# A change to a kernel

A Trainium2 kernel in Tile. Each change is traced through the code before it is run; then its result is given, and at the end why.

## The inputs

From the reference program:

~~~python
D_MODEL = 2048
BATCH = 1
SEQ = 256
DEPTH = 2
CONV_DIM = D_MODEL // 2
CONV_WIDTH = 31
NSA_HEADS = 16
NSA_HEAD_DIM = 64
NSA_KV_HEADS = 4
NSA_GROUP = NSA_HEADS // NSA_KV_HEADS
N_BRANCH = 3
CMP_LEN = 32
CMP_STRIDE = 16
CMP_HIDDEN = 2 * NSA_HEAD_DIM
SEL_LEN = 64
SEL_TOPK = 16
WINDOW = 512
Q_BLOCK = 128
FORCE_BONUS = 1e3
NEG_INF = -1e30
POOL_WINDOWS = (2, 4, 8, 16)
POOL_GROUPS = len(POOL_WINDOWS)
POOL_DIM = D_MODEL // POOL_GROUPS
D_FF = 4 * D_MODEL
EPS = 1e-6
Q_COLS = NSA_HEADS * NSA_HEAD_DIM
KV_COLS = NSA_KV_HEADS * NSA_HEAD_DIM
GATE_COLS = NSA_HEADS * N_BRANCH
IN_COLS = 2 * CONV_DIM + Q_COLS + 2 * N_BRANCH * KV_COLS + GATE_COLS
N_EVEN = (DEPTH + 1) // 2
N_ODD = DEPTH // 2
kernel_name = "hybrid_conv_nsa_pool_block"
_drawn_inputs = setup_inputs
def setup_inputs(seed: int = 0) -> dict:
    key = jax.random.key(seed)
    ks = jax.random.split(key, 24)
    nrm = lambda k, shape, s: jax.random.normal(k, shape, jnp.float32) * s
    dh = NSA_HEAD_DIM
    return {
        "x": nrm(ks[0], (BATCH, SEQ, D_MODEL), 1.0),
        "mix_norm": 1.0 + nrm(ks[1], (DEPTH, D_MODEL), 0.02),
        "mlp_norm": 1.0 + nrm(ks[2], (DEPTH, D_MODEL), 0.02),
        "w_mlp_in": nrm(ks[3], (DEPTH, D_MODEL, D_FF), D_MODEL ** -0.5),
        "w_mlp_out": nrm(ks[4], (DEPTH, D_FF, D_MODEL), D_FF ** -0.5),
        "w_in": nrm(ks[5], (N_EVEN, D_MODEL, IN_COLS), D_MODEL ** -0.5),
        "w_out": nrm(ks[6], (N_EVEN, D_MODEL, D_MODEL), D_MODEL ** -0.5),
        "conv_w": nrm(ks[7], (N_EVEN, CONV_WIDTH, CONV_DIM), CONV_WIDTH ** -0.5),
        "conv_b": nrm(ks[8], (N_EVEN, CONV_DIM), 0.01),
        "conv_ln_g": 1.0 + nrm(ks[9], (N_EVEN, CONV_DIM), 0.02),
        "conv_ln_b": nrm(ks[10], (N_EVEN, CONV_DIM), 0.01),
        "cmp_pos_k": nrm(ks[11], (N_EVEN, CMP_LEN, dh), 0.1),
        "cmp_pos_v": nrm(ks[12], (N_EVEN, CMP_LEN, dh), 0.1),
        "cmp_k_w1": nrm(ks[13], (N_EVEN, CMP_LEN * dh, CMP_HIDDEN), (CMP_LEN * dh) ** -0.5),
        "cmp_k_w2": nrm(ks[14], (N_EVEN, CMP_HIDDEN, dh), CMP_HIDDEN ** -0.5),
        "cmp_v_w1": nrm(ks[15], (N_EVEN, CMP_LEN * dh, CMP_HIDDEN), (CMP_LEN * dh) ** -0.5),
        "cmp_v_w2": nrm(ks[16], (N_EVEN, CMP_HIDDEN, dh), CMP_HIDDEN ** -0.5),
        "pool_w": nrm(ks[17], (N_ODD, POOL_GROUPS, POOL_DIM, POOL_DIM), POOL_DIM ** -0.5),
        "pool_scale": 1.0 + nrm(ks[18], (N_ODD, D_MODEL), 0.02),
        "final_norm": 1.0 + nrm(ks[19], (D_MODEL,), 0.02),
    }
def setup_inputs(seed=0):
    import zlib
    import numpy as np
    out = dict(_drawn_inputs(seed))
    spreads = {}
    factors = {'mix_norm': 3.814,
     'conv_b': 20.045,
     'conv_ln_g': 22.73,
     'conv_ln_b': 52.198,
     'cmp_pos_k': 8.0,
     'pool_scale': 17.466,
     'final_norm': 8.496,
     'mlp_norm': 7.187,
     'cmp_pos_v': 7.582}
    for name, (base, spread) in spreads.items():
        noise = np.random.default_rng([zlib.crc32(name.encode()), seed]).standard_normal(out[name].shape)
        drawn = base * np.exp(spread * noise) if base else spread * noise
        out[name] = __import__('jax').numpy.asarray(drawn.astype(out[name].dtype))
    for name, factor in factors.items():
        out[name] = (out[name] * factor).astype(out[name].dtype)
    return out
~~~

## The kernel

This version passes the check below. Parts that the changes do not touch are left out, as marked.

~~~python
from contextlib import ExitStack
import numpy as np
import concourse.bass as bass
import concourse.tile as tile
from concourse import mybir
from concourse._compat import with_exitstack
F32 = mybir.dt.float32
F32R = mybir.dt.float32r
AF = mybir.ActivationFunctionType
ALU = mybir.AluOpType
AX = mybir.AxisListType.X
PSUM = bass.MemoryType.PSUM
P = 128
S = 256
D = 2048
FF = 8192
KT = D // P
CONV = 1024
CW = 31
HEADS = 16
DH = 64
NCMP = 15
EPS = 1e-6
NEG = -1e30
AHEAD_DMA = 2
AHEAD_SPLIT = 2
RAW_BUFS = 3
PLAIN = 3
WARM = 4
RHO, SLACK = 0.9, 2.0
W_BUFS = 3
LAST_TAP = (1, 0)
DENSE = 8
O_ORDER = ((0, 0), (1, 0), (0, 1), (1, 1), (2, 0), (2, 1), (3, 0), (3, 1))
V_MIX0, V_MIX1, V_MLP0, V_MLP1, V_CB, V_LNG, V_LNB, V_PK, V_PV, V_PS, V_GF = 0, 16, 32, 48, 64, 72, 80, 88, 104, 120, 136
POOL_W = (2, 4, 8, 16)
class Meter:
    def __init__(self, engine):
        self.engine, self.t = engine, 0.0
    def __getattr__(self, name):
        fn = getattr(self.engine, name)
        def call(*args, **kw):
            n = max(int(np.prod(x.shape[1:])) for x in args if hasattr(x, "shape"))
            self.t += 0.06 + n / 960 + (0.06 if name == "scalar_tensor_tensor" else 0)
            return fn(*args, **kw)
        return call
class Weights:
    def __init__(self, nc, vector, pool, src, n):
        self.vector = vector
        self.nc, self.pool, self.src, self.n = nc, pool, src, n
        self.raw, self.parts = {}, {}
        self.loaded = self.split = self.used = 0
        self.done, self.cut, self.lead, self.work, self.hold = 0.0, 2, 0, self.pieces(), True
    def load(self, pieces=1):
        t = self.pool.tile([P, D], F32, tag="raw", bufs=RAW_BUFS, name="wraw")
        n = D // pieces
        for i in range(pieces):
            self.nc.sync.dma_start(t[:, i * n:(i + 1) * n], self.src[self.loaded, :, i * n:(i + 1) * n])
            yield
        self.raw[self.loaded] = t
        self.loaded += 1
    def load_to(self, k):
        while self.loaded <= min(k, self.n - 1):
            for _ in self.load():
                pass
    def pieces(self):
        nc = self.nc
        while self.split < self.n:
            if self.split >= PLAIN:
                raw = self.raw.pop(self.split)
                hi = self.pool.tile([P, D], F32R, tag="whi", bufs=W_BUFS, name="whi")
                lo = self.pool.tile([P, D], F32R, tag="wlo", bufs=W_BUFS, name="wlo")
                self.parts[self.split] = (hi, lo)
                cut = self.cut
                for h in range(cut):
                    c = slice(h * (D // cut), (h + 1) * (D // cut))
                    nc.scalar.activation(hi[:, c], raw[:, c], AF.Copy)
                    self.done = (h + 0.5) / cut
                    yield
                    self.vector.tensor_sub(lo[:, c], raw[:, c], hi[:, c].bitcast(F32))
                    self.done = (h + 1) / cut
                    if h < cut - 1:
                        yield
            self.split += 1
            self.done = 0.0
            yield
    def advance(self, k):
        while not self.hold and self.split < self.n and self.split + self.done < k:
            next(self.work)
    def quarter(self, q):
        self.advance(self.used + AHEAD_SPLIT - 1 + (q + 1) / 4)
    def next(self, k=4):
        u = self.used
        self.used += 1
        self.load_to(u + AHEAD_SPLIT + AHEAD_DMA)
        self.advance(u + AHEAD_SPLIT + self.lead)
        parts = (self.raw.pop(u),) if u < PLAIN else self.parts.pop(u)
        return [t.rearrange("p (k f) -> p k f", k=k) for t in parts]
@with_exitstack
def trunk(ctx: ExitStack, tc: tile.TileContext, a: dict, out: bass.AP, dump: dict | None = None):
# ... lines 101 to 103 left out
    const = ctx.enter_context(tc.tile_pool(name="const", bufs=1, side="left"))
    wpool = ctx.enter_context(tc.tile_pool(name="wpool", bufs=1, side="left"))
    act = ctx.enter_context(tc.tile_pool(name="act", bufs=1, side="left"))
    vector = Meter(nc.vector)
    pe = [0.0]
    def mm(out, w, x, **kw):
        n = int(np.prod(x.shape[1:]))
        pe[0] += max(4 * n / 2400, 0.214) if x.dtype == F32 else max(n / 2400 + 0.0025, 0.107)
        nc.tensor.matmul(out, w, x, **kw)
    W = Weights(nc, vector, wpool, a["ws"], a["ws"].shape[0])
    xraw = act.tile([P, KT, S], F32, tag="xr", bufs=1, name="xraw")
    vec = const.tile([P, a["vec"].shape[1]], F32, name="vec")
    nc.scalar.dma_start(vec, a["vec"])
    first = W.load(4)
    for j in range(4):
        nc.sync.dma_start(xraw[:, 4 * j:4 * j + 4], a["xT"][:, 4 * j:4 * j + 4])
        next(first)
    for _ in first:
        pass
    W.load_to(RAW_BUFS - 1)
    ident = const.tile([P, P], F32, name="ident")
    nc.scalar.dma_start(ident, a["ident"])
    identr = const.tile([P, P], F32R, name="identr")
    neg_half = const.tile([P, 2], F32, name="neg_half")
    vector.memset(neg_half, -0.5)
    onesm = const.tile([P, P], F32, name="onesm")
    vector.memset(onesm, 1.0 / CONV)
    def rms(ss, scale=1.0 / D):
        ms = const.tile([P, 2], F32, tag="ms", bufs=2, name="ms")
        vector.tensor_scalar(ms, ss, scale, EPS, op0=ALU.mult, op1=ALU.add)
        r = const.tile([P, 2], F32, tag="r", bufs=2, name="r")
        nc.gpsimd.tensor_tensor(r, ms, neg_half, op=ALU.pow)
        return r
    def transpose(out, src):
        n = src.shape[0]
        pe[0] += 0.218
        nc.tensor.transpose(out, src, ident[0:n, 0:n])
    def split_evac(hi, lo, src):
        nc.scalar.activation(hi, src, AF.Copy)
        vector.tensor_sub(lo, src, hi.bitcast(F32))
    xT = [None] * 4
    x = None
    def split_x_tiles(dts, g0):
        for dt in dts:
            if dt % 4 == 0:
                xT[dt // 4] = act.tile([P, 4, 512], F32R, tag="xT", bufs=4, name="xT")
            nc.scalar.activation(xT[dt // 4][:, dt % 4, 0:256], x[:, dt], AF.Copy, scale=vec[:, g0 + dt:g0 + dt + 1])
        for dt in dts:
            t = xT[dt // 4][:, dt % 4]
            vector.scalar_tensor_tensor(t[:, 256:512], x[:, dt], vec[:, g0 + dt:g0 + dt + 1], t[:, 0:256].bitcast(F32),
                                        op0=ALU.mult, op1=ALU.subtract)
    with ExitStack() as mx:
        mix = mx.enter_context(tc.tile_pool(name="mix", bufs=1, side="right", reuse_waits="tile"))
        ps1 = mx.enter_context(ExitStack())
        ps = ps1.enter_context(tc.tile_pool(name="ps1", bufs=1, space=PSUM, reuse_waits="tile"))
        def acc1(n=256, dt=F32):
            return ps.tile([P, 512], dt, tag="acc", bufs=8, name="acc")[:, 0:n]
        zeros = mix.tile([P, 512], F32, tag="p", bufs=3, name="zeros")
        vector.memset(zeros, 0.0)
        for _ in range(WARM):
            mm(acc1(512), onesm, zeros, start=True, stop=True)
        def token_sum(src, out):
            for tok in range(2):
                mm(out[:, tok:tok + 1], src[:, tok * P:(tok + 1) * P], onesm[:, 0:1], start=(tok == 0), stop=True,
                   skip_group_check=True)
        def to_rows(src, t, out):
            for tok in range(2):
                transpose(t[:, tok * P:(tok + 1) * P], src[:, tok:tok + 1].to_broadcast([P, P]))
            nc.scalar.activation(out, t, AF.Copy)
        x32 = [mix.tile([P, 8, S], F32, tag="q8", bufs=2, name="x32") for _ in range(2)]
        sqt = mix.tile([P, 2, 4, S], F32, tag="e8", bufs=1, name="sq", padded_shape=[P, 2, 5, S])
        sq = [sqt[:, i] for i in range(2)]
        for j in range(4):
            xj = xraw[:, 4 * j:4 * j + 4]
            for dt in range(4 * j, 4 * j + 4):
                nc.scalar.activation(x32[j // 2][:, dt % 8], xraw[:, dt], AF.Copy,
                                     scale=vec[:, V_MIX0 + dt:V_MIX0 + dt + 1])
            vector.tensor_mul(sq[min(j, 1)], xj, xj)
# ... lines 182 to 186 left out
        r0 = const.tile([P, 2], F32, name="r0")
        rbc = mix.tile([P, S], F32, name="rbc")
        pss = acc1(2)
        def start_steps():
            yield lambda: (token_sum(sq[0][:, 0], pss), vector.tensor_copy(r0, rms(pss, CONV / D)))
            yield lambda: (to_rows(r0, acc1(), rbc), split_x())
        def split_x():
            lo = []
            for j in range(4):
                xn = xraw[:, 4 * j:4 * j + 4]
                vector.tensor_tensor(xn, x32[j // 2][:, 4 * (j % 2):4 * (j % 2) + 4],
                                        rbc[:, None].to_broadcast([P, 4, 256]), op=ALU.mult)
                t = act.tile([P, 4, 512], F32R, tag="xT", bufs=4, name="xT")
                nc.scalar.activation(t[:, :, 0:256], xn, AF.Copy)
                lo.append(lambda t=t, xn=xn: vector.tensor_sub(t[:, :, 256:512], xn, t[:, :, 0:256].bitcast(F32)))
                if j:
                    lo.pop(0)()
                xT[j] = t
            lo.pop(0)()
            W.hold = False
        cw = const.tile([P, 8, CW], F32, name="cw")
        nc.scalar.dma_start(cw, a["cw"])
        conv = None
        steps = [lambda: None] * 4 + list(start_steps())
        def pump(all=False):
            nonlocal conv
            while conv is not None and (all or vector.t < RHO * pe[0] + SLACK):
                what = next(conv, "end")
                if what == "end":
                    conv = None
                elif what == "wait":
                    return
        def beside(q):
            W.quarter(q)
            pump()
            if steps:
                steps.pop(0)()
        ln_steps = []
        def unit_cols(acc):
            w = W.next(16)
            for u in range(4):
                X = xT[u]
                for k in range(4):
                    kk_ = 4 * u + k
                    st, sp = kk_ == 0, kk_ == 15
                    if len(w) == 1:
                        mm(acc, w[0][:, kk_], x32[kk_ // 8][:, kk_ % 8], start=st, stop=sp)
                    else:
                        hi, lo = w
                        mm(acc, hi[:, kk_], X[:, k, 0:256], start=st, stop=False)
                        mm(acc, hi[:, kk_], X[:, k, 256:512], start=False, stop=False)
                        mm(acc, lo[:, kk_], X[:, k, 0:256], start=False, stop=sp)
                beside(u)
        def mm3_toks(acc, X, k, hi, lo, tok, first, last):
            xh, xl = X[:, k, tok * P:(tok + 1) * P], X[:, k, 256 + tok * P:256 + (tok + 1) * P]
            mm(acc, xh, hi, start=first, stop=False)
            mm(acc, xh, lo, start=False, stop=False)
            mm(acc, xl, hi, start=False, stop=last)
        csum = mix.tile([P, S], F32, name="csum")
        def conv_ops():
            for c0 in range(0, 8, 2):
                while c0 + 1 >= conv_ready:
                    yield "wait"
                for j in range(CW):
                    for ct in (c0, c0 + 1):
                        o, w = cacc[:, ct], cw[:, ct, j:j + 1]
                        if j == 0:
                            vector.tensor_scalar(o, cin[:, ct, 0:256], w, vec[:, V_CB + ct:V_CB + ct + 1],
                                                    op0=ALU.mult, op1=ALU.add)
                        else:
                            vector.scalar_tensor_tensor(o, cin[:, ct, j:j + 256], w, o, op0=ALU.mult, op1=ALU.add)
                        yield
                if c0 == 0:
                    vector.tensor_add(csum, cacc[:, 0], cacc[:, 1])
                else:
                    for ct in (c0, c0 + 1):
                        vector.tensor_add(csum, csum, cacc[:, ct])
                        yield
        conv = conv_ops()
        def glu(g, late_g, a, late_a, out):
            sg = mix.tile([P, 256], F32, tag="row", bufs=4, name="sg")
            if late_g:
                vector.tensor_mul(sg, g, rbc)
            nc.scalar.activation(sg, sg if late_g else g, AF.Sigmoid)
            if late_a:
                vector.tensor_mul(sg, sg, rbc)
            vector.tensor_mul(out, a, sg)
        conv_ready = 0
        for ct in range(8):
            g, a_ = acc1(), acc1()
            late = [W.used + i < PLAIN for i in range(2)]
            unit_cols(g)
            unit_cols(a_)
            if ct == 0:
                ctile = act.tile([P, 8 * 286 + 8 * 256], F32, tag="xr", bufs=1, name="ctile")
                cin = ctile[:, 0:8 * 286].rearrange("p (c t) -> p c t", c=8)
                cacc = ctile[:, 8 * 286:].rearrange("p (c t) -> p c t", c=8)
                nc.gpsimd.memset(cin[:, :, 0:30], 0.0)
            glu(g, late[0], a_, late[1], cin[:, ct, 30:286])
            conv_ready = ct + 1
        w1 = []
        for i in range(2):
            t = mix.tile([P, KT, P], F32, tag="q8", bufs=2, name="w1")
            nc.gpsimd.dma_start(t, a["cmp_w1"][i])
            w1.append(t)
        w2 = const.tile([P, 2, P], F32, name="w2")
        nc.gpsimd.dma_start(w2, a["cmp_w2"])
        wgl = []
        for i in range(2):
            t = mix.tile([P, 512], F32, tag="tt", bufs=3, name="wgl")[:, 0:384]
            nc.gpsimd.dma_start(t, a["wgl"][:, i * 384:(i + 1) * 384])
            wgl.append(t.rearrange("p (k f) -> p k f", k=8))
        kk = mix.tile([P, 2, 5, 256], F32, tag="e8", bufs=1, name="kk")
# ... lines 300 to 302 left out
        for pr in range(2):
            for i in range(2):
                acc = acc1()
                unit_cols(acc)
                for s in range(2):
                    src = acc[64 * s:64 * s + 64]
                    nc.scalar.activation(kk[0:64, pr, 2 * i + s], src, AF.Copy)
                    nc.scalar.activation(kk[64:128, pr, 2 * i + s, 0:255], src[:, 1:256], AF.Copy)
        kk2 = mix.tile([P, 2, 2, 2, 256], F32R, name="kk2")
        klo = mix.tile([P, 2, 2, 256], F32R, name="klo")
        v = mix.tile([P, 2, 2, 256], F32, name="v")
        def keys_values(br):
            for i in range(2):
                acc = acc1()
                unit_cols(acc)
                hi = mix.tile([P, 256], F32R, tag="row", bufs=4, name="khi")
                split_evac(hi, klo[:, i, br], acc)
                for h in range(2):
                    for o in range(2):
                        nc.scalar.activation(kk2[64 * o:64 * o + 64, i, h, br], hi[64 * h:64 * h + 64].bitcast(F32), AF.Copy)
            accs = [acc1() for _ in range(2)]
            for u in range(2):
                hi, lo = W.next(8)
                for tok in range(2):
                    for k in range(8):
                        mm3_toks(accs[tok], xT[2 * u + k // 4], k % 4, hi[:, k], lo[:, k], tok,
                                 u == 0 and k == 0, u == 1 and k == 7)
                        if k % 4 == 3:
                            beside(2 * tok + k // 4)
            for tok in range(2):
                nc.scalar.activation(v[:, br, tok], accs[tok], AF.Copy)
        hid = mix.tile([P, 2, 4, 16], F32, name="hid")
        wg = [None]
        def hidden_steps(i):
            pc = []
            def product(k0):
                if k0 == 0:
                    pc.append(acc1(75))
                for k in range(k0, k0 + 4):
                    mm(pc[0], w1[i][:, k], kk[:, i, :, 2 * k:2 * k + 225:16], start=(k == 0), stop=(k == KT - 1))
            def silu():
                pb = const.tile([P, 1], F32, tag="pb", bufs=2, name="pb")
                vector.tensor_copy(pb, pc[0][:, 60:61])
                hz = const.tile([P, 4, 15], F32, tag="hz", bufs=2, name="hz")
                vector.tensor_scalar(hz.rearrange("p g n -> p (g n)"), pc[0][:, 0:60], pb, None, op0=ALU.add)
                hs = const.tile([P, 4, 15], F32, tag="hs", bufs=2, name="hs")
                nc.scalar.activation(hs, hz, AF.Sigmoid)
                nc.gpsimd.memset(hid[:, i, :, 15:16], 0.0)
                vector.tensor_mul(hid[:, i, :, 0:15], hz, hs)
            return [lambda k0=k0: product(k0) for k0 in range(0, KT, 4)] + [silu]
        def split_gates():
            w = mix.tile([P, KT, P], F32R, tag="q8", bufs=2, name="wg")
            wg[0] = w
            for i in range(2):
                k = slice(8 * i, 8 * i + 8)
                nc.scalar.activation(w[:, k, 48:64], wgl[i][:, :, 0:16], AF.Copy, scale=0.0)
                split_evac(w[:, k, 0:48], w[:, k, 64:112], wgl[i])
        kcT = mix.tile([P, 2, 2, 2, 16], F32R, name="kcT")
        vb = mix.tile([P, 4, 4, 64], F32, name="vb")
        def cmp_keys():
            pc = acc1(64)
            mm(pc, w2[:, 0], hid[:, 0].rearrange("p g n -> p (g n)"), start=True, stop=True)
            kc = pc.rearrange("p (m h n) -> p m h n", m=2, h=2)
            nc.scalar.activation(kcT[:, :, :, 0], kc, AF.Copy)
            nc.scalar.activation(kcT[:, :, :, 1], kc, AF.Copy, scale=0.0)
            for half in range(2):
                b = slice(64 * half, 64 * half + 64)
                vector.tensor_sub(kcT[b, :, half, 1], kc[b, :, half], kcT[b, :, half, 0].bitcast(F32))
        hv = mix.tile([P, 4, 4, 32], F32, tag="p", bufs=3, name="hv")
        nc.gpsimd.memset(hv, 0.0)
        nc.gpsimd.memset(vb, 0.0)
        def cmp_vals():
            for r in range(4):
                nc.scalar.activation(hv[:, :, r, 0:16], hid[:, 1], AF.Copy)
        def cmp_vals2():
            pc = acc1()
            for g in range(4):
                mm(pc[:, g * 64:(g + 1) * 64], hv[:, g].rearrange("p r n -> p (r n)"), w2[:, 1, 0:64],
                   start=True, stop=True)
            for r in range(4):
                nc.scalar.activation(vb[32 * r:32 * r + 32, :, r], pc[32 * r:32 * r + 32].rearrange(
                    "p (g d) -> p g d", g=4), AF.Copy)
        nop = lambda: None
        steps += [nop, nop] + hidden_steps(0) + hidden_steps(1) + [split_gates, cmp_keys,
                                                                   cmp_vals, nop, nop, cmp_vals2]
        keys_values(0)
        keys_values(1)
        assert not steps
        gates = mix.tile([P, 2, HEADS, 3], F32, name="gates")
        pg = acc1()[0:112]
        for k in range(KT):
            X, w = xT[k // 4], wg[0][:, k]
            mm(pg, w[:, 0:112], X[:, k % 4, 0:256], start=(k == 0), stop=False, skip_group_check=True)
            mm(pg[0:64], w[:, 0:64], X[:, k % 4, 256:512], start=False, stop=(k == KT - 1), skip_group_check=True)
        gT = mix.tile([P, 256], F32, tag="row", bufs=4, name="gT")
        nc.scalar.activation(gT[0:112], pg, AF.Copy)
        pgt = [None]
        def gates_1():
            pgt = bank("T")[:, 0:224].rearrange("p (t c) -> p t c", t=2)
            for tok in range(2):
                transpose(pgt[:, tok], gT[0:112, tok * P:(tok + 1) * P])
            g = gates.rearrange("p t h b -> p t (h b)")
            nc.scalar.activation(g, pgt[:, :, 64:112], AF.Copy)
            vector.tensor_add(g, g, pgt[:, :, 0:48])
            nc.scalar.activation(g, g, AF.Sigmoid)
        masks = const.tile([P, P + 33], F32, name="masks")
        nc.gpsimd.dma_start(masks, a["masks"])
        cmaskr = const.tile([P, P], F32R, name="cmaskr")
# ... lines 411 to 415 left out
        ps = ps2.enter_context(tc.tile_pool(name="ps2", bufs=1, space=PSUM, reuse_waits="tile"))
        o_tok = mix.tile([P, 2, 1024], F32, tag="e8", bufs=1, name="o_tok")
        qT, Pt, Tt, SM, PV, PC, PP, ab = {}, {}, {}, {}, {}, {}, {}, {}
        def bank(tag, dt=F32):
            return ps.tile([P, 512], dt, tag=tag, bufs=2, name=tag)
        def of_step(s):
            return s // 4, s // 2 % 2, 1 - s % 2
        def scores(s):
# ... lines 424 to 426 left out
            S_ = bank("S")[:, 0:2 * n].rearrange("p (b k) -> p b k", b=2)
# ... lines 428 to 431 left out
            if s % 4 == 0:
                SM[j] = const.tile([P, 2, 2, 2], F32, tag="sums", bufs=4, name="sums")
            nb = const.tile([P, 2], F32, tag="nb", bufs=3, name="nb")
            p = mix.tile([P, 2, n], F32, tag="p", bufs=3, name="p", padded_shape=[P, 2, 256])
            vector.tensor_reduce(nb, S_, axis=AX, op=ALU.max, negate=True)
            def exps():
                for br in range(2):
                    nc.scalar.activation(p[:, br], S_[:, br], AF.Exp, bias=nb[:, br:br + 1],
                                         accum_out=SM[j][:, tok, half, br:br + 1])
                return p
            Pt[s] = exps
        def transpose_p(s):
            n = 2 * (of_step(s)[2] + 1)
            p = Pt.pop(s).rearrange("p b (k q) -> p (b k) q", q=P)
            t = bank("T")
            for i in range(n):
                transpose(t[:, i * P:(i + 1) * P], p[:, i])
            def evac():
                tt = mix.tile([P, n, P], F32, tag="tt", bufs=3, name="tt", padded_shape=[P, 4, P])
                nc.scalar.activation(tt.rearrange("p b q -> p (b q)"), t[:, 0:n * P], AF.Copy)
                return tt
            Tt[s] = evac
        def transposed():
            for s in Tt:
                if callable(Tt[s]):
                    Tt[s] = Tt[s]()
        def values(s):
            j, half, tok = of_step(s)
            g = 2 * (j // 4) + half
            if s % 4 == 0:
                PV[j] = bank("PV").rearrange("p (t h b d) -> p t h b d", t=2, h=2, b=2)
            tt = Tt.pop(s)
            nk = tok + 1
            for br in range(2):
                for kb in range(nk):
                    mm(PV[j][:, tok, half, br], tt[:, br * nk + kb], v[:, br, kb, g * 64:(g + 1) * 64],
                       start=(s % 4 == 0 and br == 0 and kb == 0), stop=(kb == nk - 1), skip_group_check=True)
        def o_view(m, r):
            return o_tok[:, :, m * 512:(m + 1) * 512].rearrange("p t (h r d) -> p t h r d", h=2, r=4)[:, :, :, r]
        def combine(j):
            m, r = divmod(j, 4)
            w = const.tile([P, 2, 2, 2], F32, tag="w", bufs=2, name="w")
            vector.reciprocal(w, SM.pop(j))
            vector.tensor_mul(w, w, gates[:, :, 8 * m + r:8 * m + r + 5:4, 1:3])
            tmp = mix.tile([P, 2, 2, 2, 64], F32, tag="ln", bufs=3, name="cmb")
            vector.tensor_tensor(tmp.rearrange("p t h b d -> p (t h b) d"),
                                    PV.pop(j).rearrange("p t h b d -> p (t h b) d"),
                                    w.rearrange("p t h b -> p (t h b)")[:, :, None].to_broadcast([P, 8, 64]),
                                    op=ALU.mult)
            vector.tensor_add(o_view(m, r), tmp[:, :, :, 0], tmp[:, :, :, 1])
        def step(s):
            def run():
                transposed()
                if 0 <= s - 1 < 32:
                    Pt[s - 1] = Pt[s - 1]()
                if 0 <= s - 2 < 32:
                    transpose_p(s - 2)
                if s < 32:
                    scores(s)
                if 0 <= s - 4 < 32:
                    values(s - 4)
                if s >= 8 and s % 4 == 0:
                    combine((s - 8) // 4)
            return run
        def cmp_scores(j):
# ... lines 497 to 503 left out
            if r == 0:
                PC[m] = mix.tile([P, 2, 2, 4, 16], F32, tag="scm", bufs=1, name="scm")
            lo = const.tile([P, 2, 2, 16], F32, tag="sclo", bufs=2, name="sclo")
# ... lines 507 to 510 left out
        def cmp_exp(m):
            PP[m] = mix.tile([P, 2, 2, 4, 32], F32, tag="pp", bufs=1, name="pp")
            nc.gpsimd.memset(PP[m], 0.0)
            cm = const.tile([P, 16], F32, tag="cm", bufs=2, name="cm")
            s3 = PC[m].rearrange("p t h r n -> p (t h r) n")
            vector.tensor_reduce(cm, s3, axis=AX, op=ALU.max)
            vector.tensor_tensor(s3, s3, cm[:, :, None].to_broadcast([P, 16, 16]), op=ALU.subtract)
            nc.scalar.activation(s3, s3, AF.Exp)
        def cmp_weigh(m):
            s3 = PC[m].rearrange("p t h r n -> p (t h r) n")
            sm = const.tile([P, 2, 2, 4], F32, tag="csm", bufs=2, name="csm")
# ... lines 522 to 532 left out
        def cmp_transpose(m):
            transposed()
            t = bank("T")
            for tok in range(2):
                for half in range(2):
                    i = 2 * tok + half
                    transpose(t[:, i * P:(i + 1) * P], PC[m][:, tok, half].rearrange("p r n -> p (r n)"))
            pcT = mix.tile([P, 2, 2, P], F32, tag="ln", bufs=3, name="pcT")
            nc.scalar.activation(pcT.rearrange("p t g q -> p (t g q)"), t, AF.Copy)
            PC[m] = pcT
        def cmp_values(m):
            transposed()
            for half in range(2):
                g = 2 * m + half
                pv = bank("T")
                for tok in range(2):
                    mm(pv[:, tok * 256:(tok + 1) * 256], PC[m][:, tok, half], vb[:, g].rearrange("p r d -> p (r d)"),
                       start=(tok == 0), stop=True, skip_group_check=True)
                o = o_tok[:, :, g * 256:(g + 1) * 256]
                vector.tensor_add(o, o, pv.rearrange("p (t d) -> p t d", t=2))
        yc = [None, None]
        ln = {}
        def ln_mean():
            transposed()
            pm = bank("T")[:, 0:256]
            mm(pm, onesm, csum, start=True, stop=True)
            ln["mean"] = mix.tile([P, 256], F32, tag="row", bufs=4, name="mean")
            nc.scalar.activation(ln["mean"], pm, AF.Copy)
        def pair(i):
            return cacc[:, 2 * i:2 * i + 2]
        def ln_center(i):
            vector.tensor_tensor(pair(i), pair(i), ln["mean"][:, None].to_broadcast([P, 2, 256]), op=ALU.subtract)
        def ln_square(i):
            ln[i] = mix.tile([P, 2, 256], F32, tag="ln", bufs=3, name="sq")
            nc.scalar.activation(ln[i], pair(i), AF.Square)
        def ln_add(i):
            sq = ln.pop(i)
            if i == 0:
                vector.tensor_add(csum, sq[:, 0], sq[:, 1])
            else:
                for k in range(2):
                    vector.tensor_add(csum, csum, sq[:, k])
        def ln_var():
            transposed()
            pv = bank("T")[:, 0:2]
            token_sum(csum, pv)
            ln["rstd"] = rms(pv, 1.0)
        def ln_rows():
            transposed()
            out = mix.tile([P, 256], F32, tag="row", bufs=4, name="rstd")
            to_rows(ln["rstd"], bank("T")[:, 0:256], out)
            ln["rstd"] = out
        def ln_scale(i):
            for ct in (2 * i, 2 * i + 1):
                vector.scalar_tensor_tensor(cacc[:, ct], cacc[:, ct], vec[:, V_LNG + ct:V_LNG + ct + 1],
                                               ln["rstd"], op0=ALU.mult, op1=ALU.mult)
        def bias(ct):
            return vec[:, V_LNB + ct:V_LNB + ct + 1]
        def ln_sigmoid(i):
            ln[i] = mix.tile([P, 2, 256], F32, tag="ln", bufs=3, name="lsg")
            for k in range(2):
                ct = 2 * i + k
                nc.scalar.activation(ln[i][:, k], cacc[:, ct], AF.Sigmoid, bias=bias(ct))
        def ln_swish(i):
            sg = ln.pop(i)
            for k in range(2):
                ct = 2 * i + k
                vector.scalar_tensor_tensor(cacc[:, ct], cacc[:, ct], bias(ct), sg[:, k], op0=ALU.add, op1=ALU.mult)
        def y_part(i, h):
            if i % 2 == 0 and yc[i // 2] is None:
                yc[i // 2] = mix.tile([P, 4, 512], F32R, tag="q8", bufs=2, name="yc")
            return yc[i // 2][:, 2 * (i % 2):2 * (i % 2) + 2, 256 * h:256 * h + 256]
        def ln_hi(i):
            nc.scalar.activation(y_part(i, 0), pair(i), AF.Copy)
        def ln_lo(i):
            vector.tensor_sub(y_part(i, 1), pair(i), y_part(i, 0).bitcast(F32))
        def pipelined(*stages):
            return [both(*[one(f, t - k) for k, f in enumerate(stages) if 0 <= t - k < 4])
                    for t in range(3 + len(stages))]
# ... lines 612 to 616 left out
        def o_transposed(m, b):
            if not yo:
                yo.extend(act.tile([P, 4, 512], F32R, tag="xT", bufs=4, name="yo") for _ in range(2))
            transposed()
            tp = bank("T")
            for d2 in range(2):
                dt = 4 * m + 2 * b + d2
                for tok in range(2):
                    transpose(tp[:, d2 * 256 + tok * P:d2 * 256 + (tok + 1) * P], o_tok[:, tok, dt * P:(dt + 1) * P])
            split_evac(yo[m][:, 2 * b:2 * b + 2, 0:256], yo[m][:, 2 * b:2 * b + 2, 256:512],
                       tp.rearrange("p (d t) -> p d t", d=2))
        W.cut = 4
        steps += [gates_1]
        for j in range(8):
# ... lines 631 to 633 left out
            qT[j] = mix.tile([P, 2, 256], F32R, tag="q", bufs=2, name="q")
# ... lines 635 to 663 left out
        def load_x(i, n, tag, bufs):
            t = (act if tag == "xT" else mix).tile([P, n, S], F32, tag=tag, bufs=bufs, name="xt",
                                                   padded_shape=[P, 8, S])
            nc.sync.dma_start(t, a["xT"][:, 4 * i:4 * i + n])
            for q in range(n // 4):
                xt[i + q] = t[:, 4 * q:4 * q + 4]
        load_x(0, 8, "xT", 4)
        load_x(2, 4, "xT", 4)
        def o_half():
            if ln_steps and conv is None:
                ln_steps.pop(0)()
            for _ in range(2 if len(steps) > DENSE else 1):
                if steps:
                    steps.pop(0)()
            pump()
        def out_unit(acc, Y, u, between, done):
            hi, lo = W.next()
            order = [(k, i) for k in range(4) for i in range(2)] if u == 0 else [(k, i) for i in range(2) for k in range(4)]
            for n, (k, i) in enumerate(order):
                X = Y[:, k]
# ... lines 684 to 694 left out
        accs = {}
        for dc, u in O_ORDER:
# ... lines 697 to 701 left out
            if u == 1 and dc == 0:
                while steps:
                    steps.pop(0)()
                o_transposed(1, 0)
                o_transposed(1, 1)
                load_x(3, 4, "e8", 1)
            def add(i):
                d = xt[dc][:, 2 * i:2 * i + 2]
                vector.tensor_add(d, d, accs[dc][i])
            out_unit(accs[dc], yo[u], u, o_half, add)
            if (dc, u) == LAST_TAP:
                pump(all=True)
        while len(ln_steps) > 2:
            ln_steps.pop(0)()
        if "cacc" in dump:
            nc.sync.dma_start(dump["cacc"], cacc)
        if "o_tok" in dump:
            nc.sync.dma_start(dump["o_tok"], o_tok)
        ps2.close()
        ps = ctx.enter_context(tc.tile_pool(name="ps3", bufs=1, space=PSUM, reuse_waits="tile"))
        def bank3():
            return ps.tile([P, 512], F32, tag="acc", bufs=8, name="acc")
        x = act.tile([P, KT, S], F32, tag="xr", bufs=1, name="x")
        for dc, u in O_ORDER:
            if u == 0:
                accs[dc] = [bank3().rearrange("p (f t) -> p f t", f=2) for _ in range(2)]
            def finish(i):
                dt = 4 * dc + 2 * i
                vector.tensor_add(x[:, dt:dt + 2], xt[dc][:, 2 * i:2 * i + 2], accs[dc][i])
                split_x_tiles((dt, dt + 1), V_MLP0)
            out_unit(accs[dc], yc[u], u, lambda: ln_steps and ln_steps.pop(0)(), finish)
        if "x1" in dump:
            nc.sync.dma_start(dump["x1"], x)
    W.lead, W.cut = 1, 2
    mlp = ctx.enter_context(tc.tile_pool(name="mlp", bufs=1, side="right", reuse_waits="tile"))
    def add_squares(dt, ssq, add=True):
        if dt == 0:
            nc.scalar.activation(ssq, x[:, dt], AF.Square)
        else:
            j = mlp.tile([P, 256], F32, tag="sq", bufs=2, name="sq")
            nc.scalar.activation(j, x[:, dt], AF.Square)
            if add:
                vector.tensor_add(ssq, ssq, j)
            return j
    def ssq_tile():
        return mlp.tile([P, 256], F32, tag="ssq", bufs=2, name="ssq")
    def unit_wide(acc, X):
        hi, lo = W.next(16)
        for k in range(16):
            Xk = X[k // 4][:, k % 4]
            if k < 15:
                mm(acc, hi[:, k], Xk, start=(k == 0), stop=False)
            mm(acc[:, 0:256], lo[:, k], Xk[:, 0:256], start=False, stop=False)
        mm(acc, hi[:, 15], Xk, start=False, stop=True)
    def both_halves(acc):
        b = mlp.tile([P, 256], F32, tag="b", bufs=3, name="b")
        nc.scalar.activation(b, acc[:, 256:512], AF.Copy)
        t = mlp.tile([P, 256], F32, tag="t", bufs=3, name="t")
        vector.tensor_add(t, acc[:, 0:256], b)
        return t
    def hidden(acc, h):
        t = both_halves(acc)
        vector.scalar_tensor_tensor(t, t, 0.0, t, op0=ALU.max, op1=ALU.mult)
        split_evac(h[:, 0:256], h[:, 256:512], t)
    def h_tile():
        return mlp.tile([P, 4, 512], F32R, tag="h", bufs=5, name="h")
    def first_hidden(out):
        accs = [bank3() for _ in range(4)]
        for u in range(4):
            hi, lo = W.next()
            for ft in range(4):
                f = slice(ft * P, (ft + 1) * P)
                for k in range(4):
                    X = xT[u][:, k]
                    last = u == 3 and k == 3
                    if not last:
                        mm(accs[ft], hi[:, k, f], X, start=(u == 0 and k == 0), stop=False)
                    mm(accs[ft][:, 0:256], lo[:, k, f], X[:, 0:256], start=False, stop=False)
                    if last:
                        mm(accs[ft], hi[:, k, f], X, start=False, stop=True)
                if last:
                    hidden(accs[ft], out[:, ft])
            yield
    def run_mlp(after, first=None):
        ssq = ssq_tile()
        r2 = mlp.tile([P, 256], F32, tag="r2", bufs=2, name="r2")
        for c in range(4):
            hT = []
            for ft in range(16):
                if ft % 4 == 0:
                    hT.append(h_tile())
                if c == 0 and ft < 4:
                    if ft == 0:
                        for _ in first_hidden(hT[0]) if first is None else first(hT):
                            pass
                    continue
                acc = bank3()
                unit_wide(acc, xT)
                hidden(acc, hT[-1][:, ft % 4])
                if c == 0 and 4 <= ft < 12:
                    add_squares(2 * ft - 8, ssq)
                    add_squares(2 * ft - 7, ssq)
                if c == 0 and ft == 14:
                    pr = bank3()[:, 0:256]
                    mm(pr, onesm, ssq, start=True, stop=True)
                    vector.tensor_scalar(r2, pr, CONV / D, EPS, op0=ALU.mult, op1=ALU.add)
                    vector.reciprocal(r2, r2)
            for dt in range(16):
                acc = bank3()
                if c == 3 and dt == 15:
                    hi, lo = W.next(16)
                    acc = acc[:, 0:256]
                    for k in range(16):
                        X = hT[k // 4][:, k % 4]
                        mm(acc, hi[:, k], X[:, 0:256], start=(k == 0), stop=False)
                        mm(acc, hi[:, k], X[:, 256:512], start=False, stop=False)
                        mm(acc, lo[:, k], X[:, 0:256], start=False, stop=(k == 15))
                    t = mlp.tile([P, 256], F32, tag="t", bufs=3, name="t")
                    vector.tensor_mul(t, acc, r2)
                else:
                    unit_wide(acc, hT)
                    t = both_halves(acc)
                    vector.tensor_mul(t, t, r2)
                vector.tensor_add(x[:, dt], x[:, dt], t)
                if c == 3:
                    after(dt)
    def factor(parts):
        pss = bank3()[:, 0:2]
        for i, ssq in enumerate(parts):
            for tok in range(2):
                mm(pss[:, tok:tok + 1], ssq[:, tok * P:(tok + 1) * P], onesm[:, 0:1], start=(i == 0 and tok == 0),
                   stop=True, skip_group_check=True)
        return rms(pss, CONV / D)
    pm = mlp.tile([P, 2, 4, 256], F32R, name="pm")
    for i in range(2):
        pmf = mlp.tile([P, 4, 256], F32, tag="z", bufs=4, name="pmf")
        nc.scalar.dma_start(pmf.rearrange("p g t -> p (g t)"), a["pm"][:, i * 1024:(i + 1) * 1024])
        nc.scalar.activation(pm[:, i], pmf, AF.Copy)
    first_cols = mlp.tile([P, 4, 15], F32, name="first_cols")
    nc.scalar.dma_start(first_cols.rearrange("p g t -> p (g t)"), a["first_cols"].to_broadcast([P, 60]))
    psw = mlp.tile([P, KT], F32, name="psw")
    for gi in range(4):
        vector.tensor_scalar(psw[:, 4 * gi:4 * gi + 4], vec[:, V_PS + 4 * gi:V_PS + 4 * gi + 4],
                                1.0 / POOL_W[gi], None, op0=ALU.mult)
    ssq1 = ssq_tile()
    def after0(dt):
        split_x_tiles((dt,), V_MIX1)
        add_squares(dt, ssq1)
    run_mlp(after0)
    if "x2" in dump:
        nc.sync.dma_start(dump["x2"], x)
    def pool_project(gi):
        hi, lo = W.next()
        acc = [bank3() for _ in range(2)]
        X = xT[gi]
        for k in range(4):
            for tok in range(2):
                xh, xl = (X[:, k, i * 256 + tok * P:i * 256 + (tok + 1) * P] for i in range(2))
                mm(acc[tok], xh, hi[:, k], start=(k == 0), stop=False)
                mm(acc[tok], xh, lo[:, k], start=False, stop=False)
                mm(acc[tok], xl, hi[:, k], start=False, stop=(k == 3))
        return acc
    def pool_split(acc):
        z = [mlp.tile([P, 2, 512], F32R, tag="z", bufs=4, name="z") for _ in range(2)]
        for tok in range(2):
            nc.scalar.activation(z[tok][:, 0], acc[tok], AF.Copy, scale=r1[:, tok:tok + 1])
        for tok in range(2):
            vector.scalar_tensor_tensor(z[tok][:, 1], acc[tok], r1[:, tok:tok + 1], z[tok][:, 0].bitcast(F32),
                                        op0=ALU.mult, op1=ALU.subtract)
        return z
    def pool_mean(gi, z):
        acc = [bank3().rearrange("p (f t) -> p f t", f=2) for _ in range(2)]
        for ft in range(4):
            o, f = acc[ft // 2][:, ft % 2], slice(ft * P, (ft + 1) * P)
            for i in range(2):
                mm(o, z[0][:, i, f], pm[:, 0, gi], start=(ft % 2 == 0 and i == 0), stop=False, skip_group_check=True)
                mm(o[:, P:256], z[1][:, i, f], pm[:, 1, gi, P:256], start=False, stop=(i == 1), skip_group_check=True)
        for i in range(2):
            o = acc[i][:, :, 0:15]
# ... lines 881 to 886 left out
    def pool_and_first(hT):
        pool_mean(1, z1)
        units = first_hidden(hT[0])
        z2 = pool_split(proj2)
        next(units)
        pool_mean(2, z2)
        z3 = pool_split(proj3)
        next(units)
        pool_mean(3, z3)
        yield from units
# ... lines 897 to 905 left out
    def last(dt):
        sq = add_squares(dt, ssq2, dt < 15)
        if dt == 15:
            sums.append(factor([ssq2, sq]))
        nc.scalar.activation(x[:, dt], x[:, dt], AF.Copy, scale=vec[:, V_GF + dt:V_GF + dt + 1])
    run_mlp(last, pool_and_first)
    row = bank3()[:, 0:256]
    for tok in range(2):
        transpose(row[:, tok * P:(tok + 1) * P], sums[0][:, tok:tok + 1].to_broadcast([P, P]))
    rs = mlp.tile([P, 256], F32, tag="t", bufs=3, name="rs")
    nc.scalar.activation(rs, row, AF.Copy)
    d0 = 0
    for n in (4, 4, 4, 2, 2):
        d = x[:, d0:d0 + n]
        vector.tensor_tensor(d, d, rs[:, None].to_broadcast([P, n, 256]), op=ALU.mult)
        nc.sync.dma_start(out[:, d0:d0 + n], d)
        d0 += n
def _units(w, k, f):
    K, F = w.shape
    u = w.reshape(K // (k * P), k, P, F // f, f).transpose(3, 0, 2, 1, 4)
    return u.reshape(-1, P, k * f)
def _layout(i):
    f = np.float32
    n = {k: np.asarray(v) for k, v in i.items()}
    w_in, w_out = n["w_in"][0], n["w_out"][0]
    col = lambda c0, m=512: w_in[:, c0:c0 + m]
    q = w_in[:, 2048:3072].reshape(D, 2, 2, 4, 64).transpose(0, 1, 3, 2, 4).reshape(D, 1024)
    glu = [_units(col(c, 1024), 16, P) for c in (1024, 0)]
    parts = [np.stack(glu, 1).reshape(-1, P, D), _units(col(3072), 16, P)]
    for c in (3584, 4096):
        parts += [_units(col(c, 256), 16, P), _units(col(c + 256, 256), 8, 256)]
# ... lines 937 to 940 left out
    def mlp(l):
        for c in range(4):
            fs = slice(c * 2048, (c + 1) * 2048)
            w1 = n["w_mlp_in"][l][:, fs]
            if c == 0:
                yield _units(w1[:, :512], 4, 512)
                w1 = w1[:, 512:]
            yield _units(w1, 16, P)
            yield _units(n["w_mlp_out"][l][fs], 16, P)
    parts += list(mlp(0))
    parts += [_units(n["pool_w"][0][g], 4, 512) for g in range(4)]
    parts += list(mlp(1))
    rows = [n["mix_norm"], n["mlp_norm"], n["conv_b"], n["conv_ln_g"], n["conv_ln_b"], n["cmp_pos_k"], n["cmp_pos_v"],
            n["pool_scale"], n["final_norm"]]
# ... lines 955 to 961 left out
    valid = ok.any(1)[:P, None]
    pm = np.zeros((S, 4, S))
    cnt = np.minimum(t[None] + 1, np.array(POOL_W)[:, None])
    for g, w in enumerate(POOL_W):
        back = t[None, :] - t[:, None]
        pm[:, g] = ((back >= 0) & (back < w)) - (back == 0) * cnt[g][None]
    pm = pm.reshape(2, P, 4, S).transpose(1, 0, 2, 3).reshape(P, 2048)
    first_cols = (np.array(POOL_W)[:, None] / cnt[:, :15]).reshape(1, 60)
    c = np.ascontiguousarray
    return {
        "xT": c(n["x"][0].T.reshape(KT, P, S).transpose(1, 0, 2)),
        "ws": np.concatenate(parts),
        "wgl": c(w_in[:, 4608:].reshape(KT, P, 48).transpose(1, 0, 2).reshape(P, KT * 48)),
        "cmp_w1": c(w1), "cmp_w2": c(w2), "vec": c(vec),
        "cw": c(n["conv_w"][0].reshape(CW, 8, P).transpose(2, 1, 0)),
        "ident": np.eye(P, dtype=f), "masks": np.concatenate([cm, madd, valid], 1).astype(f), "pm": pm.astype(f),
        "first_cols": first_cols.astype(f),
    }
def kernel(**inputs):
    import concourse.bacc as bacc
    from concourse.bass_utils import run_bass_kernel_spmd
    arrays = _layout(inputs)
    nc = bacc.Bacc("TRN2", target_bir_lowering=False, num_devices=1)
    aps = {k: nc.dram_tensor(f"in_{k}", v.shape, mybir.dt.from_np(v.dtype), kind="ExternalInput").ap()
           for k, v in arrays.items()}
    out = nc.dram_tensor("out", (P, KT, S), F32, kind="ExternalOutput").ap()
    with tile.TileContext(nc) as tc:
        trunk(tc, aps, out)
    r = run_bass_kernel_spmd(nc, [{f"in_{k}": v for k, v in arrays.items()}], core_ids=[0])
    return r.results[0]["out"].transpose(2, 1, 0).reshape(1, S, D)
~~~

## The check

Each version is built for the chip and then run in the instruction-level simulator with its race detector on. The run must end, and the outputs must be finite and agree with the reference within bounds. A version can fail by a data race, a semaphore race, a deadlock, NaN or inf, wrong values, a read of memory that it has not written, or a refusal by the build. The simulator fills memory that was never written with NaN and refuses most reads of bytes that still belong to an earlier tile. Tile gives a tile its slot at its first write; tiles of one tag take their slots in the order in which the code first writes them, while other ready work may be reordered; a deadlock over slots is found when the kernel is built.

## Change 1, to the kernel above

~~~diff
--- before.py
+++ after.py
@@ -25,8 +25,8 @@
 AHEAD_DMA = 2
 AHEAD_SPLIT = 2
 RAW_BUFS = 3
-PLAIN = 3
-WARM = 4
+PLAIN = 4
+WARM = 3
 RHO, SLACK = 0.9, 2.0
 W_BUFS = 3
 LAST_TAP = (1, 0)
@@ -53,12 +53,12 @@
         self.done, self.cut, self.lead, self.work, self.hold = 0.0, 2, 0, self.pieces(), True
     def load(self, pieces=1):
         t = self.pool.tile([P, D], F32, tag="raw", bufs=RAW_BUFS, name="wraw")
-        n = D // pieces
+        u, n = self.loaded, D // pieces
+        self.raw[u] = t
+        self.loaded += 1
         for i in range(pieces):
-            self.nc.sync.dma_start(t[:, i * n:(i + 1) * n], self.src[self.loaded, :, i * n:(i + 1) * n])
+            self.nc.sync.dma_start(t[:, i * n:(i + 1) * n], self.src[u, :, i * n:(i + 1) * n])
             yield
-        self.raw[self.loaded] = t
-        self.loaded += 1
     def load_to(self, k):
         while self.loaded <= min(k, self.n - 1):
             for _ in self.load():
@@ -114,18 +114,20 @@
     xraw = act.tile([P, KT, S], F32, tag="xr", bufs=1, name="xraw")
     vec = const.tile([P, a["vec"].shape[1]], F32, name="vec")
     nc.scalar.dma_start(vec, a["vec"])
-    first = W.load(4)
+    first = [W.load(4), W.load(4)]
     for j in range(4):
         nc.sync.dma_start(xraw[:, 4 * j:4 * j + 4], a["xT"][:, 4 * j:4 * j + 4])
-        next(first)
-    for _ in first:
-        pass
+        for f in first:
+            next(f)
+    for f in first:
+        next(f, None)
     W.load_to(RAW_BUFS - 1)
     ident = const.tile([P, P], F32, name="ident")
     nc.scalar.dma_start(ident, a["ident"])
     identr = const.tile([P, P], F32R, name="identr")
     neg_half = const.tile([P, 2], F32, name="neg_half")
     vector.memset(neg_half, -0.5)
+    nc.scalar.activation(const.tile([P, 2], F32, name="table"), neg_half, AF.Square)
     onesm = const.tile([P, P], F32, name="onesm")
     vector.memset(onesm, 1.0 / CONV)
     def rms(ss, scale=1.0 / D):
@@ -207,7 +209,7 @@
         cw = const.tile([P, 8, CW], F32, name="cw")
         nc.scalar.dma_start(cw, a["cw"])
         conv = None
-        steps = [lambda: None] * 4 + list(start_steps())
+        steps = [lambda: None] * 3 + list(start_steps())
         def pump(all=False):
             nonlocal conv
             while conv is not None and (all or vector.t < RHO * pe[0] + SLACK):
@@ -222,20 +224,21 @@
             if steps:
                 steps.pop(0)()
         ln_steps = []
-        def unit_cols(acc):
-            w = W.next(16)
+        def unit_cols(*accs):
+            ws = [W.next(16) for _ in accs]
             for u in range(4):
                 X = xT[u]
-                for k in range(4):
-                    kk_ = 4 * u + k
-                    st, sp = kk_ == 0, kk_ == 15
-                    if len(w) == 1:
-                        mm(acc, w[0][:, kk_], x32[kk_ // 8][:, kk_ % 8], start=st, stop=sp)
-                    else:
-                        hi, lo = w
-                        mm(acc, hi[:, kk_], X[:, k, 0:256], start=st, stop=False)
-                        mm(acc, hi[:, kk_], X[:, k, 256:512], start=False, stop=False)
-                        mm(acc, lo[:, kk_], X[:, k, 0:256], start=False, stop=sp)
+                for acc, w in zip(accs, ws):
+                    for k in range(4):
+                        kk_ = 4 * u + k
+                        st, sp = kk_ == 0, kk_ == 15
+                        if len(w) == 1:
+                            mm(acc, w[0][:, kk_], x32[kk_ // 8][:, kk_ % 8], start=st, stop=sp)
+                        else:
+                            hi, lo = w
+                            mm(acc, hi[:, kk_], X[:, k, 0:256], start=st, stop=False)
+                            mm(acc, hi[:, kk_], X[:, k, 256:512], start=False, stop=False)
+                            mm(acc, lo[:, kk_], X[:, k, 0:256], start=False, stop=sp)
                 beside(u)
         def mm3_toks(acc, X, k, hi, lo, tok, first, last):
             xh, xl = X[:, k, tok * P:(tok + 1) * P], X[:, k, 256 + tok * P:256 + (tok + 1) * P]
@@ -275,8 +278,11 @@
         for ct in range(8):
             g, a_ = acc1(), acc1()
             late = [W.used + i < PLAIN for i in range(2)]
-            unit_cols(g)
-            unit_cols(a_)
+            if ct == 0:
+                unit_cols(g, a_)
+            else:
+                unit_cols(g)
+                unit_cols(a_)
             if ct == 0:
                 ctile = act.tile([P, 8 * 286 + 8 * 256], F32, tag="xr", bufs=1, name="ctile")
                 cin = ctile[:, 0:8 * 286].rearrange("p (c t) -> p c t", c=8)
@@ -833,10 +839,11 @@
                    stop=True, skip_group_check=True)
         return rms(pss, CONV / D)
     pm = mlp.tile([P, 2, 4, 256], F32R, name="pm")
-    for i in range(2):
+    def load_pm(i):
         pmf = mlp.tile([P, 4, 256], F32, tag="z", bufs=4, name="pmf")
         nc.scalar.dma_start(pmf.rearrange("p g t -> p (g t)"), a["pm"][:, i * 1024:(i + 1) * 1024])
-        nc.scalar.activation(pm[:, i], pmf, AF.Copy)
+        return lambda: nc.scalar.activation(pm[:, i], pmf, AF.Copy)
+    pm_parts = [load_pm(i) for i in range(2)]
     first_cols = mlp.tile([P, 4, 15], F32, name="first_cols")
     nc.scalar.dma_start(first_cols.rearrange("p g t -> p (g t)"), a["first_cols"].to_broadcast([P, 60]))
     psw = mlp.tile([P, KT], F32, name="psw")
@@ -847,6 +854,8 @@
     def after0(dt):
         split_x_tiles((dt,), V_MIX1)
         add_squares(dt, ssq1)
+        if pm_parts:
+            pm_parts.pop()()
     run_mlp(after0)
     if "x2" in dump:
         nc.sync.dma_start(dump["x2"], x)
@@ -915,7 +924,7 @@
     rs = mlp.tile([P, 256], F32, tag="t", bufs=3, name="rs")
     nc.scalar.activation(rs, row, AF.Copy)
     d0 = 0
-    for n in (4, 4, 4, 2, 2):
+    for n in (1, 2, 3, 4, 4, 2):
         d = x[:, d0:d0 + n]
         vector.tensor_tensor(d, d, rs[:, None].to_broadcast([P, n, 256]), op=ALU.mult)
         nc.sync.dma_start(out[:, d0:d0 + n], d)
~~~

### Trace

1. The hunks, in order.
 - Constants: `PLAIN` 3 to 4 (units 0 to 3 stay unsplit), `WARM` 4 to 3 (one warm matmul and one "acc" bank fewer).
 - `Weights.load`: registers `raw[u]` and raises `loaded` before the DMAs. Tag "raw", 3 slots.
 - Start of `trunk`: two load generators interleaved with the four `xraw` DMAs.
 - A new const tile "table", [128, 2] F32, written by a Square activation that reads `neg_half`.
 - `steps`: 3 empty entries instead of 4, ahead of the two start steps.
 - `unit_cols(*accs)`: several units share one pass over u, with one `beside(u)` per u.
 - `ct == 0` calls `unit_cols(g, a_)` once.
 - `pm`: the two Copy activations move into `after0`. Tag "z", 4 slots.
 - Output chunks: (1, 2, 3, 4, 4, 2).

2. Load generators. Does unit 1 get the wrong index? The body starts only at the first `next(f)`. At j=0 the first generator sets u=0 and loaded=1, and the second sets u=1 and loaded=2. Each issues pieces 0..3 over j=0..3, with slices of 512 columns. `next(f, None)` then ends both. `W.load_to(RAW_BUFS - 1)` is load_to(2), which loads unit 2 only. Three raw tiles fill three slots, and every piece uses its local `u`.

3. Raw slots under the doubled `W.next`. The first call has u=0, so `self.load_to(u + AHEAD_SPLIT + AHEAD_DMA)` loads units 3 and 4. The second has u=1 and loads unit 5. Unit 3 takes unit 0's slot after its matmuls, unit 4 takes unit 1's, and unit 5 takes unit 2's. Could unit 5 close a cycle? Unit 2's readers are the matmuls of ct=1. They need raw 2, already loaded, and `x32`, but nothing from unit 5 or from a split. The DMAs of 3 and 4 stand ahead of 5 and wait only for the matmuls of units 0 and 1, whose operands are already requested. No cycle arises.

4. Splits with `PLAIN = 4`. `pieces()` only increments `split` for 0..3 and starts `whi`/`wlo` at unit 4, which ct=2 reads. Units 2 and 3 are used raw with `x32`, and `late` is true for both. At ct=2, `W.used` is 4, so late is false and `len(w)` is 2. The indices agree.

5. Joint accumulation. `g` and `a_` are separate `acc1()` tiles, each [P, 512] F32, one bank each. For each, start is set at kk_=0 and stop at kk_=15. The interleaved groups therefore lie in different banks, and the zero region described in the Trainium skill's PSUM page stays inside one bank, so neither start clears the other's bits.

6. Count of steps before the first `glu`. Before the change, ct=0 made two calls of `unit_cols`, thus 8 calls of `beside`. Four empties, the token sum on the fifth and `to_rows`/`split_x` on the sixth all ran before `glu`. After the change the list is
 `steps = [lambda: None] * 3 + list(start_steps())`
 which is 5 entries. The joint call runs `beside(u)` for u=0, 1, 2, 3 only:
 - u=0: empty.
 - u=1: empty.
 - u=2: empty.
 - u=3: `token_sum(sq[0][:, 0], pss)` and the copy into `r0`.

 One entry is left: `(to_rows(r0, acc1(), rbc), split_x())`.

7. Does anything else write `rbc` in time? The tile is made by `rbc = mix.tile([P, S], F32, name="rbc")` and its only printed writer is the `nc.scalar.activation(out, t, AF.Copy)` inside `to_rows`. The left-out lines 182 to 186 come before the tile exists. `pump()` inside `beside` can only advance `conv_ops`, which yields "wait" because `conv_ready` is 0, and `W.quarter` does nothing while `hold` is true. Between the joint call and `glu` stand only the creation of `ctile`, its views and the memset of `cin`.

8. The consumer. At ct=0, `late` was taken before the call with `W.used` = 0, so it is [True, True]. `glu(g, late[0], a_, late[1], ...)` emits
 `vector.tensor_mul(sg, g, rbc)`
 and, after the sigmoid, `vector.tensor_mul(sg, sg, rbc)`. In program order both precede any write of `rbc`. The write arrives at the first `beside` of ct=1, inside `unit_cols(g)` for unit 2. Can Tile's reordering repair this? Dependencies follow program order, so the later write is a write-after-read against these multiplies and is held behind them. The read finds no producer on any schedule. The bytes of `rbc`, 1024 per partition, were not written under that name.

9. Does the same shift cause a deadlock first? `ctile` shares tag "xr", bufs=1, with `xraw`, and `split_x` still reads and writes `xraw` at ct=1. The memset of `cin` and the last multiply of `glu`, which writes `cin`, therefore wait for those later accesses. `split_x` needs `rbc`, whose write waits for the two multiplies of `glu` that read it. Those write only `sg` and need neither `cin` nor `ctile`. The multiply that writes `cin` is a third instruction, so `split_x` can be scheduled ahead of it as other ready work. The chain is open if the reading multiplies may be placed. What the builder does with a reader that precedes the first write of its tile, when the slot is given at that write, is not printed. A refusal or a stuck schedule over this same read remains possible.

10. The "table" activation. `neg_half` is written by `vector.memset(neg_half, -0.5)` just above. The input is SBUF F32 [128, 2], the output an own SBUF tile that nobody reads. Immediate scale and bias are legal on ScalarE.

11. Moved `pm` copies. `pm_parts` holds two closures, and `pop()` takes i=1 at dt=0 and i=0 at dt=1. `after0` is called for dt=0..15 at c=3, so both halves are written before `pool_mean` reads `pm` after `run_mlp(after0)`. Each closure has its own `pmf` and `i` from its call of `load_pm`. The two "z" tiles have their DMAs issued at once, and the printed tag has 4 slots. No reader moves ahead of its writer here.

12. Output chunks. d0 takes 0, 1, 3, 6, 10, 14 and ends at 16. Every column block of `x` is scaled and stored once. One fewer warm matmul changes no value, since the warm banks are never read.

13. Weighing. The load rewrite, raw slots, PSUM groups, `pm` and the tail hold. The fault is the halved number of `beside` calls at ct=0 against five queued entries: `rbc` is read in the first `glu` before its first write, certain on every schedule. The expected report is a read of never-written memory at that multiply. Less likely forms of the same fault are a build-time stop over the unplaced tile, or NaN reaching later work.

Verdict before the run: it reads memory that it has not written, or goes out of bounds (chance of passing: 3 in 100).

### Result

The version deadlocked.

~~~text
DeadlockException: Deadlock detected!
Tile ctile_190 (needed by I-191, InstMemset from kernel.py::290) is waiting for a slot of tag 'xr' of pool 'act' (bufs=1); all of that tag's slots are held by xraw_66.
Tile wraw_243 (needed by I-244, InstDMACopy from kernel.py::60) is waiting for a slot of tag 'raw' of pool 'wpool' (bufs=3); all of that tag's slots are held by wraw_147, wraw_149, wraw_199.
If the tiles on a line above must be live at the same time, raise bufs= for their tag or give some of them another tag.
  line 997, in kernel: with tile.TileContext(nc) as tc:
~~~

## Trying a fix

Steps 6 to 9 found it: five entries, four `beside` calls. `split_x` is queued after `ctile_190`, whose memset I-191 waits for `xraw_66`. `wraw_243`, unit 7 by count, waits for the split of unit 4, which comes later still. `split_x` must precede `glu`; dropping one empty step does that.

~~~diff
--- before.py
+++ after.py
@@ -210,5 +210,5 @@
         nc.scalar.dma_start(cw, a["cw"])
         conv = None
-        steps = [lambda: None] * 3 + list(start_steps())
+        steps = [lambda: None] * 2 + list(start_steps())
         def pump(all=False):
             nonlocal conv
~~~

The joint pass now runs two empty steps, the token sum at u=2 and `to_rows` with `split_x` at u=3. So `rbc` is written before `glu`, and every use of `xraw` precedes `ctile`. Clearing `hold` earlier starts the split of unit 4 in ct=1, after its load. The accumulators still fit eight banks in turn: three warm, `g`, `a_`, `pss`, the row tile and the next `g`. The left-out lines 182 to 186 remain a small risk. Chance of passing: 88 in 100.

The patched version passed the check.

The run confirms that emitting `split_x` before `glu` clears the deadlock; the patched version was not run on a chip. The patch cures the fault and keeps the joint pass. It gives up one empty entry, so the token sum comes one `beside` earlier. Draining `steps` just before `ctile` should, by the same order, also do, but it was not run. That `wraw_243` is unit 7 remains a count, which no message states, and no hunk was tested alone.

## Why change 1 failed

The rule comes from the message and Tile's stated behaviour: a tag with one slot passes to its next tile only when all accessors of the previous tile are done. A use of the old tile that is written after the new tile's first write therefore holds that write back, and if the use cannot itself be placed ahead of that write, the ordering stops. Before the change 8 `beside` calls against 6 entries kept that order. Which link kept `split_x` from being placed ahead of the memset is not named, nor is what kept the split of unit 4 from freeing its raw slot.

On a chip. The build stops while the instructions are being ordered, so no program exists and nothing reaches a chip.

The trace in hindsight. Step 6 found the leftover entry and steps 7 and 8 the unwritten `rbc`, which is a real fault of this version; the patched version does not have it. Step 9 went wrong. It had the chain `ctile` to `xraw` to `split_x` to `rbc`, then called it "open if the reading multiplies may be placed" and assumed that `split_x` "can be scheduled ahead" of the multiply into `cin`. Neither was checked. So the words "Steps 6 to 9 found it" above hold for the leftover entry and for the chain, but not for the deadlock, which step 9 set aside.

Step 13 then ranked the read as met first, though a slot deadlock is found at build, before any simulator read.

Step 3 closed the raw slots at unit 5 and stopped. It did not follow units 6 and 7. Unit 6 needs only the slot that the plain matmuls of unit 3 free, but unit 7 needs the split of unit 4, which `W.hold` holds back until `split_x` is emitted.

To carry over. When a change lowers the number of calls that drain a queue of deferred steps, recount calls against entries and check that no single-slot tile is first written before a still-queued step uses the slot's previous holder. If such a chain appears, weigh a build-time slot deadlock ahead of any fault that only a run can show.
